# A change to a kernel

A Trainium2 kernel in raw Bass. Each change is traced through the code before it is run; then its result is given, and at the end why.

## The inputs

From the reference program:

~~~python
D_MODEL = 1024
BATCH = 1
SEQ = 256
DEPTH = 1
DEC_BATCH = 8
DEC_SEQ = 4
PAST_LEN = 1024
PAGE_SIZE = 128
ATTN_WIDTH = D_MODEL // 2
SSM_WIDTH = D_MODEL - ATTN_WIDTH
HEAD_DIM = 64
N_HEADS = ATTN_WIDTH // HEAD_DIM
DILATED_GROUPS = ((128, 1), (512, 4), (2048, 16))
MAX_WINDOW = max(w for w, _ in DILATED_GROUPS)
SSM_GROUP = 16
N_SSM_GROUPS = SSM_WIDTH // SSM_GROUP
SSM_STATE = 64
MIX_IN = 3 * ATTN_WIDTH + SSM_WIDTH
N_EXPERTS = 32
TOP_K = 4
D_FF = D_MODEL
SWIGLU_LIMIT = 7.0
SWIGLU_ALPHA = 1.702
MOE_BLOCK = 128
RMS_EPS = 1e-5
NEG_INF = -1e30
kernel_name = "hymba_dilated_s5_moe_step"
~~~

The reference program's inputs, by name, type and shape:

~~~text
x_prompt: float32 [1, 256, 1024]
x_sample: float32 [8, 4, 1024]
cache_k: float32 [1, 8, 1024, 8, 64]
cache_v: float32 [1, 8, 1024, 8, 64]
state_ssm_re: float32 [1, 8, 32, 64]
state_ssm_im: float32 [1, 8, 32, 64]
norm_mix_g: float32 [1, 1024]
w_in: float32 [1, 1024, 2048]
attn_out_norm_g: float32 [1, 512]
ssm_a_re: float32 [1, 32, 64]
ssm_a_im: float32 [1, 32, 64]
ssm_log_dt: float32 [1, 32]
ssm_b_re: float32 [1, 32, 64, 16]
ssm_b_im: float32 [1, 32, 64, 16]
ssm_c_re: float32 [1, 32, 16, 64]
ssm_c_im: float32 [1, 32, 16, 64]
ssm_d: float32 [1, 32, 16]
w_glu: float32 [1, 512, 512]
b_glu: float32 [1, 512]
ssm_out_norm_g: float32 [1, 512]
w_out: float32 [1, 1024, 1024]
norm_ffn_g: float32 [1, 1024]
w_router: float32 [1, 1024, 32]
b_router: float32 [1, 32]
w_moe1: float32 [1, 32, 1024, 2048]
b_moe1: float32 [1, 32, 2048]
w_moe2: float32 [1, 32, 1024, 1024]
b_moe2: float32 [1, 32, 1024]
norm_final_g: float32 [1024]
~~~

## The kernel

This version passes the check below. Parts that the changes do not touch are left out, as marked.

~~~python
from contextlib import ExitStack
import numpy as np
import concourse.bass as bass
from concourse import mybir
F32 = mybir.dt.float32
I32 = mybir.dt.int32
U32 = mybir.dt.uint32
ALU = mybir.AluOpType
ACT = mybir.ActivationFunctionType
AX = mybir.AxisListType.X
P = 128
D = 1024
J = D // P
SEQ, NB, NSEQ = 256, 8, 4
NS = NB * NSEQ
NTOK = SEQ + NS
TILES = [(0, P), (P, P), (SEQ, NS)]
# ... lines 18 to 22 left out
CAP = 32
NQ = D // (P // CAP)
CHUNKS = -(-NTOK // CAP)
NI = 16
HALF = SEQ // 2
# ... lines 28 to 86 left out
def decoder_step(nc, I, O):
    with ExitStack() as ctx:
# ... lines 89 to 93 left out
        tmp = sb("tmp", [P, 4096])
# ... lines 95 to 115 left out
        accT = sb("accT", [P, J, NTOK])
        uni = sb("uni", [P, 9440])
        qkvu = uni[:, 0:16 * NTOK].rearrange("p (c t) -> p c t", c=16)
        kT4 = accT[:, :, :].rearrange("p c t -> p (c t)")[:, 0:2048].rearrange("p (c n) -> p c n", c=4)
        kT1 = kv[:, 6 * 2560:6 * 2560 + 640].rearrange("p (c n) -> p c n", c=4)
        xn = uni[:, 0:3 * D].rearrange("p (t d) -> p t d", t=3)
        e_tab = uni[:, 4608:8704].rearrange("p (r i t) -> p r i t", r=2, i=NI)
        h = uni[:, 0:3072].rearrange("p (t d) -> p t d", t=3)
        at = [3072]
        def moe_buf(n):
            at[0] += n
            return uni[:, at[0] - n:at[0]]
# ... lines 128 to 140 left out
        b1_rows = uni[:, 6464:6464 + 512]
        e_tmp = tmp[:, 0:2048].rearrange("p (a i t) -> p a i t", a=2, i=NI)
        scb = uni[:, 4608:5376].rearrange("p (b n) -> p b n", b=2)
        prb = uni[:, 5376:6144].rearrange("p (b n) -> p b n", b=2)
        ptb = uni[:, 6144:6912].rearrange("p (b n) -> p b n", b=2)
        smp = tmp[:, 0:512].rearrange("p (a n) -> p a n", a=4)
        s_s = tmp[:, 0:672]
        p_s = [tmp[:, 672:1344], tmp[:, 1344:2016]]
        p_T = tmp[:, 2016:2784]
        qz = tmp[:, 2784:3808].rearrange("p (c b n) -> p c b n", c=4, b=NB)
        o_s = [tmp[:, 672:1184], tmp[:, 0:512]]
# ... lines 152 to 155 left out
        mixer = sb("mixer", [P, 8 * NTOK])
        yS = mixer[:, 0:4 * NTOK].rearrange("p (c t) -> p c t", c=4)
        aT = mixer[:, 4 * NTOK:].rearrange("p (c t) -> p c t", c=4)
        w_glu = sb("w_glu", [P, 4, 512])
        slots = [ring_w[:, n, :] for n in range(8)]
        slots += [kvr_flat[:, 0:2048], tmp[:, 0:2048], tmp[:, 2048:4096], w_glu.rearrange("p j n -> p (j n)"), mixer[:, 0:2048]]
        slots += [ring_w[:, n, :] for n in range(8, NPIECE)]
        slots += [uni[:, 7392:9440], accT.rearrange("p c t -> p (c t)")[:, 0:2048]]
        slots = [flat.rearrange("p (m n) -> p m n", m=2) for flat in slots] + [late_slot]
        par = sb("par", [P, 256])
        ld = sb("ld", [P, 4])
        prm = low_buf(24 * NI).rearrange("p (k i) -> p k i", k=24)
        PA_LR, PA_LI, PA_RD, PA_TH, PA_R, PA_C, PA_S, PA_AR, PA_AI, PA_FR, PA_FI = range(11)
        s5 = ring[:, 4:6, :].rearrange("p s n -> p (s n)")
        s5_at = [0]
        def s5_buf(n):
            s5_at[0] += n
            return s5[:, s5_at[0] - n:s5_at[0]]
        xb = tmp[:, 2048:3072].rearrange("p (r n) -> p r n", r=2)
        cnat = tmp[:, 3072:4096].rearrange("p (r b n) -> p r b n", r=2, b=4)
        bT = s5_buf(1024).rearrange("p (r n) -> p r n", r=2)
        cT = s5_buf(1024).rearrange("p (r n) -> p r n", r=2)
        h0row = sb("h0row", [P, 2, P])
# ... lines 179 to 194 stand in the diff
        bro = sb("bro", [P, NEXP])
        ones = sb("ones", [P, P])
        kvg = uni[:, 6912:8064]
        sqa = uni[:, 4608:5760].rearrange("p (b t) -> p b t", b=4)
        sqs = uni[:, 8064:9216].rearrange("p (b t) -> p b t", b=4)
        sums = uni[:, 5760:6336].rearrange("p (a t) -> p a t", a=2)
        lgT = uni[:, 4608:4608 + NTOK]
# ... lines 202 to 216 left out
        ps = ctx.enter_context(nc.psum_tensor("ps", [P, 8, 512], F32))
        names = """x con prm win0 win1 wglu wout late gff kload0 kload1 vload0 vload1 vload2 vload3 out ss ms
            rt xn dt prmT exps red xT_ps xT_d xT_a proj proj_ev bT_ps bT bu bu_used bus_ps
            hlo g1 hhi yps bus hs ysps yS_ready kvr_ps kvr qbd s_ps nm ex pn pt_ps pt o_ps aT kt_ps ktA ktD kown
            nms exs pns pts_ps pts pv aTs sto_ps sto hfin gel1 gel2 gg glu_ps glu sq sqA ssq mix mixa zero mask lgT lgs
# ... lines 222 to 228 stand in the diff
        def bc(ap, shape):
            return ap.broadcast_to(shape)
# ... lines 231 to 236 stand in the diff
        def landed(turn, k):
            return s_w[(NPIECE * turn + k) % NSLOT]
        def loads(turn, k):
            return 16 * ((NPIECE * turn + k) // NSLOT + 1)
        def piece(e, k):
# ... lines 242 to 248 left out
        def run_experts(eng, block_of, named=False):
            done = eng.alloc_register()
            eng.reg_mov(done, 0)
            def expert(turn, e, before):
                count = eng.value_load(cnt[0:1, bass.ds(e, 1)], min_val=1, max_val=NTOK)
                name = expert_at(eng, e) if named else None
                with eng.Fori(0, 2 * CAP, CAP) as p:
                    with eng.If(count > p):
                        with eng.Fori(p, 2 * p + CAP, CAP) as o:
                            with eng.If(count > 2 * o - p):
                                with eng.Fori(2 * o - p, 6 * o - 4 * p + CAP, CAP) as c:
                                    with eng.If(count > c):
                                        n = eng.snap(done, min_val=0, max_val=NEXP * CHUNKS)
                                        first = nc.s_assert_within(c, 0, CHUNKS * CAP - CAP, skip_runtime_bounds_check_because="p, o, c of the three loops give 0; 1, 2; 3 to 8 times CAP")
                                        block_of(n, turn, name, before, first)
# ... lines 264 to 271 left out
        def _(sp):
# ... lines 273 to 275 left out
            def small(dst, src):
                sp.dma_start(dst, src).then_inc(S["prm"], 16)
# ... lines 278 to 280 left out
            with nc.allow_non_contiguous_dma(reason="parameters of a few hundred words"):
                sp.dma_start(gmx, I["norm_mix_g"][0].rearrange("(p j) -> p j", j=J)).then_inc(S["gmx"], 16)
                small(ld[0:NI, 0:2], I["ssm_log_dt"][0].rearrange("(i g) -> i g", g=2))
                small(par[0:NI, 0:P], I["ssm_a_re"][0].rearrange("(i g) n -> i (g n)", g=2))
                small(par[0:NI, P:2 * P], I["ssm_a_im"][0].rearrange("(i g) n -> i (g n)", g=2))
                for r, nm in enumerate(("state_ssm_re", "state_ssm_im")):
                    small(h0row[:, r, :], I[nm][0].rearrange("b (i g) n -> (b i) (g n)", g=2))
                for r, nm in enumerate(("ssm_b_re", "ssm_b_im")):
                    small(bnat[:, r, :].rearrange("p (i c) -> p i c", i=NI), I[nm][0].rearrange("(i g) n c -> (g n) i c", g=2))
# ... lines 290 to 325 left out
            sp.wait_ge(S["hfin"], 1)
# ... lines 327 to 338 left out
            for r, nm in enumerate(("re_p", "im_p")):
                sp.dma_start(O[nm].rearrange("a b (i g) n -> (a b i) (g n)", g=2), st_out[0:NI, r, :]).then_inc(S["out"], 16)
            for r, nm in enumerate(("re_s", "im_s")):
                sp.dma_start(O[nm].rearrange("a b (i g) n -> (a b i) (g n)", g=2), st_out[:, 2 + r, :]).then_inc(S["out"], 16)
# ... lines 343 to 373 left out
            def refill(turn, following, k, ahead):
                if k < NPIECE - 1:
                    sp.wait_ge(S["w_used"], ahead * (NPIECE - 1) + (k + 1))
# ... lines 377 to 383 left out
            sp.wait_ge(S["blks"], 1)
# ... lines 385 to 405 left out
        def _(pool):
            chain = [0]
            def link(ins):
                chain[0] += 1
                ins.then_inc(S["chain_p"], 1)
                pool.wait_ge(S["chain_p"], chain[0])
# ... lines 412 to 415 left out
            pool.wait_ge(S["exps"], 1)
            link(pool.tensor_copy(e_tab[:, 0, :, 0:1], prm[:, PA_C, :].unsqueeze(2)))
            link(pool.tensor_copy(e_tab[:, 1, :, 0:1], prm[:, PA_S, :].unsqueeze(2)))
            for level in range(4):
                m = 1 << level
                re, im = e_tab[:, 0, :, 0:m], e_tab[:, 1, :, 0:m]
                cr = bc(e_tab[:, 0, :, m - 1:m], [P, NI, m])
                ci = bc(e_tab[:, 1, :, m - 1:m], [P, NI, m])
# ... lines 424 to 426 left out
                link(tt(e_tab[:, 0, :, m:2 * m], t1, t2, ALU.subtract))
                link(tt(t1, re, ci, ALU.mult))
                link(tt(t2, im, cr, ALU.mult))
                ins = tt(e_tab[:, 1, :, m:2 * m], t1, t2, ALU.add)
# ... lines 431 to 434 left out
            ar, ai = (bc(prm[:, n, :].unsqueeze(2), [P, NI, NB]) for n in (PA_AR, PA_AI))
            hv = hs[:, :, :, :].rearrange("p r i (b t) -> p r i b t", t=NSEQ)
            buv = bus.rearrange("p (i r b t) -> p r i b t", i=NI, r=2, t=NSEQ)
            h0v = h0[:, :, :].rearrange("p r (b i) -> p r i b", b=NB)
            def tq(n):
                return smp[:, n, :].rearrange("p (i b) -> p i b", i=NI)
            def sample_step(t):
                pr, pi = (h0v[:, 0], h0v[:, 1]) if t == 0 else (hv[:, 0, :, :, t - 1], hv[:, 1, :, :, t - 1])
                tt(tq(0), pr, ar, ALU.mult)
                tt(tq(1), pi, ai, ALU.mult)
                tt(tq(2), pi, ar, ALU.mult)
                link(tt(tq(3), pr, ai, ALU.mult))
                link(tt(tq(0), tq(0), tq(1), ALU.subtract))
                link(tt(tq(2), tq(2), tq(3), ALU.add))
# ... lines 449 to 456 stand in the diff
                        q = qkvu[:, c, SEQ:].rearrange("p (b t) -> p b t", t=NSEQ).unsqueeze(2)
# ... lines 458 to 484 stand in the diff
            pool.wait_ge(S["ssq"], 1)
            pool.memset(y, 0.0).then_inc(S["y"], 1)
            pool.memset(selT, 0.0).then_inc(S["selT"], 1)
            pool.memset(selg, 0.0).then_inc(S["selg"], 1)
# ... lines 489 to 492 left out
        def _(act):
# ... lines 494 to 496 left out
            act.wait_ge(S["init"], 1)
# ... lines 498 to 502 left out
            def features_out(j):
                act.wait_ge(S["xT_ps"], j + 1)
                A(accT[:, j, :], ps[:, 4 + j % 4, 0:NTOK], ACT.Copy, scale=gmx[:, j:j + 1]).then_inc(S["xT_a"], 1)
            act.wait_ge(S["prm"], 16 * NPRM)
            A(ld[0:NI, 0:2], ld[0:NI, 0:2], ACT.Exp).then_inc(S["dt"], 1)
            act.wait_ge(S["gmx"], 16)
            features_out(1)
            features_out(3)
            act.wait_ge(S["red"], 1)
            A(prm[:, PA_R, :], prm[:, PA_RD, :], ACT.Exp)
            act.wait_ge(S["red"], 2)
            A(prm[:, PA_C, :], prm[:, 11, :], ACT.Sin)
# ... lines 515 to 529 stand in the diff
                a, t = divmod(n, 3)
                rows = TILES[t][1]
                act.wait_ge(S["kvr_ps"], n + 1)
                A(kv_rows[0:rows, a, t, :], ps[0:rows, 4 + n % 2, :], ACT.Copy).then_inc(S["kvr"], 1)
            def key_tile(n):
# ... lines 535 to 537 left out
                A(keys_to(n), ps[:, 4 + n % 2, :].rearrange("p (c n) -> p c n", c=4), ACT.Copy).then_inc(S["ktA"], 1)
# ... lines 539 to 550 left out
            def prompt_out(hh):
                act.wait_ge(S["pt_ps"], hh + 1)
                A(ptb[:, hh % 2, :], ps[:, 6 + hh % 2, 0:3 * P], ACT.Copy).then_inc(S["pt"], 1)
            def probs_out(half):
                act.wait_ge(S["pts_ps"], half + 1)
                A(p_T[:, 0:512], ps[:, 0, :], ACT.Copy)
                A(p_T[:, 512:640], ps[:, 1, 0:P], ACT.Copy)
                A(p_T[0:NS, 640:768], ps[0:NS, 1, P:2 * P], ACT.Copy).then_inc(S["pts"], 1)
            def rows_of(half):
                act.wait_ge(S["pv"], half + 1)
                A(o_s[half], ps[:, 2, :], ACT.Copy).then_inc(S["o_ev"], 1)
            for b in range(4):
                keys_out(b)
            prompt_exp(0)
            key_tile(20)
            prompt_exp(1)
            key_tile(22)
            key_tile(24)
            for hh in range(H):
                prompt_out(hh)
                if hh == 0:
                    sample_exp(0)
                elif hh == 1:
                    probs_out(0)
                elif 3 <= hh <= 5:
                    keys_out(hh + 2)
                if hh == 4:
                    rows_of(0)
                if hh + 2 < H:
# ... lines 580 to 585 left out
            A(kvg, kvg, ACT.Sigmoid, scale=G_A).then_inc(S["gel2"], 1)
            rows_of(1)
            act.wait_ge(S["sto_ps"], 1)
            A(st_out[0:NI, 0:2, :], ps[0:NI, 1, 0:2 * P].rearrange("p (r n) -> p r n", r=2), ACT.Copy)
            A(st_out[:, 2:4, :], ps[:, 1, 2 * P:4 * P].rearrange("p (r n) -> p r n", r=2), ACT.Copy).then_inc(S["sto"], 1)
            for b in range(4):
                act.wait_ge(S["glu_ps"], b + 1)
                A(kvb[:, b, :], ps[:, 4 + b, 0:NTOK], ACT.Sigmoid, bias=bgl[:, b:b + 1]).then_inc(S["glu"], 1)
# ... lines 594 to 600 left out
            def early_out(jj):
                act.wait_ge(S["hT_ps"], jj + 1)
                A(accT[:, 2 * jj:2 * jj + 2, 0:P], pairs(jj)[:, :, 0:P], ACT.Copy)
                A(accT[:, 2 * jj:2 * jj + 2, SEQ:], pairs(jj)[:, :, P:P + NS], ACT.Copy).then_inc(S["xT_a"], 1)
# ... lines 605 to 617 left out
            A(accT[:, 0:4, P:2 * P], ps[:, 4, :].rearrange("p (a n) -> p a n", a=4), ACT.Copy).then_inc(S["xT_a"], 1)
            act.wait_ge(S["hT_ps"], 6)
            act.wait_ge(S["hs3"], 1)
            for t, (_, n) in enumerate(TILES):
                ins = A(h[0:n, t, :], h[0:n, t, :], ACT.Copy, scale=st[0:n, 54 + t:55 + t])
# ... lines 623 to 626 left out
            A(gT[0:2 * NEXP, :], ps[0:2 * NEXP, 6, 0:P], ACT.Copy)
            A(gT[2 * NEXP:, 0:NS], ps[2 * NEXP:3 * NEXP, 6, 0:NS], ACT.Copy).then_inc(S["gT"], 1)
            def act_pass(n, turn, e, before, first):
                act.wait_ge(S["glin"], n + 1)
                A(sig, glu_b, ACT.Sigmoid, scale=ALPHA).then_inc(S["sgm"], 1)
                act.wait_ge(S["selT_ps"], n + 1)
                A(selT, ps[:, 5, 0:3 * P], ACT.Copy).then_inc(S["selT"], 1)
                act.wait_ge(S["out_ps"], n + 1)
                A(y, ps[:, 7, 0:NQ], ACT.Copy).then_inc(S["y"], 1)
# ... lines 636 to 646 left out
        def _(dve):
            chain = [0]
            def link(ins):
                chain[0] += 1
                ins.then_inc(S["chain_v"], 1)
                dve.wait_ge(S["chain_v"], chain[0])
            tt, ts, stt = dve.tensor_tensor, dve.tensor_scalar, dve.scalar_tensor_tensor
            dve.memset(ones[:, :], 1.0)
            dve.memset(xb[:, :, :], 0.0)
            dve.memset(st[:, :], 1.0).then_inc(S["init"], 1)
# ... lines 657 to 663 left out
            dve.wait_ge(S["prm"], 16 * NPRM)
            dve.wait_ge(S["dt"], 1)
            dtb = bc(ld[0:NI, 0:2].unsqueeze(2), [NI, 2, 64])
            tt(st_out[0:NI, 0, :].rearrange("p (g n) -> p g n", g=2), par[0:NI, 0:P].rearrange("p (g n) -> p g n", g=2), dtb, ALU.mult)
            tt(st_out[0:NI, 1, :].rearrange("p (g n) -> p g n", g=2), par[0:NI, P:2 * P].rearrange("p (g n) -> p g n", g=2), dtb, ALU.mult).then_inc(S["xn"], 1)
            dve.wait_ge(S["gmx"], 16)
            def features_out(j):
                dve.wait_ge(S["xT_ps"], j + 1)
                ts(accT[:, j, :], ps[:, 4 + j % 4, 0:NTOK], gmx[:, j:j + 1], None, ALU.mult).then_inc(S["xT_d"], 1)
            features_out(0)
            features_out(2)
            dve.wait_ge(S["prmT"], 1)
            dve.tensor_copy(prm[:, 0:4, :], ps[:, 0, 0:64].rearrange("p (a i) -> p a i", a=4)).then_inc(S["red"], 1)
            dve.wait_ge(S["red"], 1)
            link(ts(prm[:, 11, :], prm[:, PA_TH, :], TWO_PI / 4, None, ALU.add))
            link(dve.tensor_copy(prm[:, 12, :], prm[:, PA_TH, :]))
            two = prm[:, 11:13, :]
            kk = prm[:, 13:15, :]
            link(ts(kk, two, 1.0 / TWO_PI, ROUND, ALU.mult, ALU.add))
            link(ts(kk, kk, -ROUND, None, ALU.add))
            link(stt(two, kk, -TP_HI, two, ALU.mult, ALU.add))
            link(stt(two, kk, -TP_LO, two, ALU.mult, ALU.add))
# ... lines 686 to 688 left out
            dve.wait_ge(S["prmT"], 2)
            link(dve.tensor_copy(h0[:, :, :], ps[:, 1, 0:2 * P].rearrange("p (r n) -> p r n", r=2)))
            dve.wait_ge(S["con"], 16)
            gm4 = bc(gmask.unsqueeze(1), [P, 4, P])
            tt(cT[:, 0, :].rearrange("p (b n) -> p b n", b=4), ps[:, 2, :].rearrange("p (b n) -> p b n", b=4), gm4, ALU.mult)
            stt(cT[:, 1, :].rearrange("p (b n) -> p b n", b=4), ps[:, 3, :].rearrange("p (b n) -> p b n", b=4), -1.0, gm4, ALU.mult, ALU.mult).then_inc(S["xn"], 1)
            dve.wait_ge(S["exps"], 1)
            q = lambda n: prm[:, n, :]
            tt(q(PA_AR), q(PA_R), q(PA_C), ALU.mult)
            link(tt(q(PA_AI), q(PA_R), q(PA_S), ALU.mult))
# ... lines 699 to 705 left out
            tt(q(20), q(PA_AI), q(PA_LR), ALU.mult)
            link(tt(q(21), q(15), q(PA_LI), ALU.mult))
            tt(q(18), q(18), q(19), ALU.add)
            link(tt(q(20), q(20), q(21), ALU.subtract))
            tt(q(PA_FR), q(18), q(16), ALU.mult)
# ... lines 711 to 718 stand in the diff
            link(tt(s4(1), v3(0), fi, ALU.mult))
            for g in range(2):
                rows = slice(64 * g, 64 * g + 64)
                dst = lambda r: xb[rows, r, :].rearrange("p (i g c) -> p i g c", i=NI, g=2)[:, :, g, :]
                tt(dst(0), s3(0)[rows], s3(1)[rows], ALU.subtract)
                ins = tt(dst(1), s4(0)[rows], s4(1)[rows], ALU.add)
            ins.then_inc(S["xn"], 1)
            def angle_level(level):
                m = 1 << level
                re, im = e_tab[:, 0, :, 0:m], e_tab[:, 1, :, 0:m]
                cr, ci = (bc(e_tab[:, r, :, m - 1:m], [P, NI, m]) for r in range(2))
                t1, t2 = (e_tmp_v[:, a].rearrange("p (i t) -> p i t", i=NI)[:, :, 0:m] for a in range(2))
# ... lines 731 to 735 left out
                tt(e_tab[:, 0, :, m:2 * m], t1, t2, ALU.subtract)
                return tt(e_tab[:, 1, :, m:2 * m], t3, t4, ALU.add)
            dve.wait_ge(S["xn"], 4)
            dve.wait_ge(S["etab_p"], 1)
            link(angle_level(4))
            link(angle_level(5))
# ... lines 742 to 781 stand in the diff
                dve.tensor_copy(aT[:, hp, 0:SEQ], ps[:, 3, 0:SEQ]).then_inc(S["aT"], 1)
            def prompt_maxima(hh):
                b = hh % 2
                dve.wait_ge(S["s_ps"], hh + 1)
                link(stt(scb[:, b, :], ps[:, 6 + b, 0:3 * P], SCALE, con[:, C_BP:C_BP + 3 * P], ALU.mult, ALU.add))
# ... lines 787 to 795 left out
            def sample_maxima(half):
# ... lines 797 to 799 left out
                stt(s_s[:, 0:512], ps[:, 0, :], SCALE, con[:, C_BS:C_BS + 512], ALU.mult, ALU.add)
                at = C_BS + 512 + 160 * half
                link(stt(s_s[:, 512:672], ps[:, 1, 0:160], SCALE, con[:, at:at + 160], ALU.mult, ALU.add))
# ... lines 803 to 816 left out
            for hh in range(H):
# ... lines 818 to 827 left out
                            key_tile(n)
                if hh in (3, 5):
                    pair_out((hh - 3) // 2)
                if hh == 6:
                    sample_maxima(1)
                if hh == 7:
                    pair_out(2)
                if hh == 0:
                    sample_maxima(0)
                    dve.wait_ge(S["ysps"], 1)
                    for blk in range(4):
                        ins = stt(yS[:, blk, SEQ:], qkvu[:, 12 + blk, SEQ:], dsk[:, blk:blk + 1], ps[:, 2, NS * blk:NS * blk + NS], ALU.mult, ALU.add)
                    ins.then_inc(S["ysv"], 1)
                    dve.wait_ge(S["ysv"], 1)
                if hh == 2:
                    link(tt(kvg, yf, yf, ALU.mult))
# ... lines 844 to 853 left out
            for half in range(2):
                for g in range(2):
                    rows = slice(64 * g, 64 * g + 64)
                    dst = aT[rows, :, SEQ + 16 * half:SEQ + 16 * half + 16].rearrange("p c (b t) -> p c b t", t=NSEQ)
                    dve.tensor_copy(dst, sel_o[rows, half, :, :, g, :]).then_inc(S["aTs"], 1)
            dve.wait_ge(S["sqA"], 1)
            dve.wait_ge(S["aTs"], 4)
            tt(aT[:, :, :], aT[:, :, :], bc(gat.unsqueeze(2), [P, 4, NTOK]), ALU.mult).then_inc(S["mixa"], 1)
            dve.tensor_reduce(sums[:, 0, :], sqa.rearrange("p b t -> p t b"), AX, ALU.add)
            for b in range(4):
                dve.wait_ge(S["glu"], b + 1)
                link(tt(sqs[:, b, :], yS[:, b, :], kvb[:, b, :], ALU.mult))
                stt(kvb[:, b, :], yS[:, b, :], gss[:, b:b + 1], kvb[:, b, :], ALU.mult, ALU.mult).then_inc(S["mix"], 1)
# ... lines 867 to 874 left out
            for k, t in enumerate(SERVED):
                n = TILES[t][1]
                dve.wait_ge(S["wo_ps"], k + 1)
                if t == 2:
                    for a in range(2):
                        for c in range(2):
                            q = 64 * a + 32 * c
                            xv = x[0:n, t, 512 * c:512 * c + 512]
                            ins = stt(xv, ps[q:q + n, 4, :], st[0:n, 42 + 2 * t + a:43 + 2 * t + a], xv, ALU.mult, ALU.add)
# ... lines 884 to 886 left out
                else:
                    b0 = 4 * t
                    xv = x[0:n, t, :].rearrange("p (a n) -> p a n", a=2)
                    link(stt(xv, ps[0:n, b0:b0 + 2, :], st[0:n, 42 + 2 * t:43 + 2 * t], xv, ALU.mult, ALU.add))
                    stt(xv, ps[0:n, b0 + 2:b0 + 4, :], st[0:n, 43 + 2 * t:44 + 2 * t], xv, ALU.mult, ALU.add).then_inc(S["x2"], 1)
# ... lines 892 to 905 left out
            dve.tensor_copy(lgT, ps[:, 5, 0:NTOK]).then_inc(S["lgs"], 1)
# ... lines 907 to 919 left out
            tt(es, lg, bc(top[:, :, 0:1], [P, 3, NEXP]), ALU.subtract).then_inc(S["rout"], 1)
# ... lines 921 to 928 left out
            tt(es, es, bc(top[:, :, 25:26], [P, 3, NEXP]), ALU.mult).then_inc(S["gates"], 1)
# ... lines 930 to 952 left out
            ts(blk_n[:, :], nblk[:, 1, :], -1.0, None, ALU.add).then_inc(S["blks"], 1)
# ... lines 954 to 957 left out
            def gating(n):
# ... lines 959 to 963 left out
                stt(lin, lin, 1.0, glu_b, ALU.add, ALU.mult).then_inc(S["swc"], 1)
# ... lines 965 to 969 left out
            def dve_pass(n, turn, e, before, first):
# ... lines 971 to 976 left out
                dve.tensor_copy(pick, bc(stack[:, bass.ds(e, 1)], [P, CAP])).then_inc(S["pick"], 1)
# ... lines 978 to 983 left out
                for q in range(P // CAP):
                    rows = slice(CAP * q, CAP * q + CAP)
# ... lines 986 to 1002 left out
            for t in range(2):
                by_quarter = lambda rows: rows.rearrange("p (q n) -> p q n", q=4)
                stt(by_quarter(x[:, t, :]), ps[:, 0:4, NQ * t:NQ * t + NQ], st[:, 66 + t:67 + t], by_quarter(g_last), ALU.mult, ALU.mult).then_inc(S["yfin"], 1)
            stt(y_quarter, ps[:, 4, 0:NQ], st[:, 68:69], g_quarter, ALU.mult, ALU.mult).then_inc(S["yfin"], 1)
        @block.tensor
        def _(pe):
            mm, tp = pe.matmul, pe.transpose
# ... lines 1010 to 1019 left out
            pe.wait_ge(S["prm"], 16 * NPRM)
            pe.wait_ge(S["xn"], 2)
            for a, src in enumerate((par[0:NI, 0:P], par[0:NI, P:2 * P], st_out[0:NI, 0, :], st_out[0:NI, 1, :])):
                ins = tp(ps[:, 0, NI * a:NI * a + NI], src, ident[0:NI, 0:NI])
            ins.then_inc(S["prmT"], 1)
# ... lines 1025 to 1030 left out
            ins.then_inc(S["prmT"], 1)
            blocks = [12, 13, 14, 15] + list(range(12))
            def project(n):
                c = blocks[n]
                if n == 0:
                    pe.wait_ge(S["win0"], 16)
                    pe.wait_ge(S["xT_a"], 4)
                    pe.wait_ge(S["xT_d"], 4)
                if n == 4:
                    pe.wait_ge(S["win1"], 48)
                if n >= 2:
                    pe.wait_ge(S["proj_ev"], n - 1)
                for j in range(J):
                    ins = mm(ps[:, 4 + n % 2, 0:NTOK], w_in[:, c // 4, j, P * (c % 4):P * (c % 4) + P], accT[:, j, :],
                             start=(j == 0), stop=(j == J - 1))
                ins.then_inc(S["proj"], 1)
            for n in range(3):
                project(n)
            pe.wait_ge(S["xn"], 4)
            for r in range(2):
                for b in range(4):
                    ins = tp(ps[:, r, P * b:P * b + P], xb[:, r, P * b:P * b + P], ident)
            ins.then_inc(S["bT_ps"], 1)
# ... lines 1054 to 1066 stand in the diff
                    rows, blk = slice(32 * (i % 4), 32 * (i % 4) + 32), i // 4
                    for r in range(2):
# ... lines 1069 to 1085 stand in the diff
                t0, rows = TILES[t]
                if n == 0:
                    pe.wait_ge(S["proj_ev"], 16)
                if n >= 2:
                    pe.wait_ge(S["kvr"], n - 1)
                for b in range(4):
                    ins = tp(ps[0:rows, 4 + n % 2, P * b:P * b + P], qkvu[:, 4 + 4 * a + b, t0:t0 + rows], ident)
# ... lines 1093 to 1099 left out
            def keys(b):
                pe.wait_ge(S[f"kload{b % 2}"], 80 * (b // 2 + 1))
                if b == 0:
                    pe.wait_ge(S["kvr"], 6)
                for n in range(5 * b, 5 * b + 5):
                    if n >= 2:
                        keys_evicted(n - 1)
                    for hp in range(4):
                        at = 512 * (n % 5) + P * hp
                        ins = tp(ps[:, 4 + n % 2, P * hp:P * hp + P], k_cache[:, b % 2, at:at + P], ident)
                    ins.then_inc(S["kt_ps"], 1)
            def scores(b):
                keys_evicted(5 * b + 4)
                keys_evicted(5 * b + 5)
                if b == 0:
                    pe.wait_ge(S["qbd"], 1)
                    pe.wait_ge(S["kown"], 1)
                if b == 4:
                    pe.wait_ge(S["pts"], 1)
                for hp in range(4):
                    mm(ps[32 * hp:32 * hp + 32, 0, :], qz[:, hp, b, :], kT4[:, hp, :], start=(b % 4 == 0), stop=(b % 4 == 3), skip_group_check=True)
                for hp in range(4):
                    ins = mm(ps[32 * hp:32 * hp + 32, 1, 0:P + NS], qz[:, hp, b, :], kT1[:, hp, :], start=(b % 4 == 0), stop=(b % 4 == 3),
                             skip_group_check=True)
                ins.then_inc(S["sc"], 1)
            def probs(half):
                pe.wait_ge(S["pns"], half + 1)
                by_batch = ident.rearrange("p (h b n) -> p b h n", h=4, b=4)
                for rt in range(5):
                    mm(ps[:, rt // 4, P * (rt % 4):P * (rt % 4) + P], p_s[half][:, P * rt:P * rt + P], by_batch, start=True, stop=True)
                mm(ps[0:NS, 1, P:2 * P], p_s[half][:, 640:672], by_batch, start=True, stop=True).then_inc(S["pts_ps"], 1)
            def values(half):
# ... lines 1132 to 1138 left out
                for rt in range(5):
                    for b4 in range(4):
                        mm(ps[32 * b4:32 * b4 + 32, 2, :], p_T[:, P * rt + 32 * b4:P * rt + 32 * b4 + 32], v_cache[:, b4, 512 * rt:512 * rt + 512],
                           start=(rt == 0), stop=False, skip_group_check=True)
                for b4 in range(4):
# ... lines 1144 to 1167 stand in the diff
                    pe.wait_ge(S["pt"], hh - 1)
                mm(ps[:, 6 + b, 0:P], qkvu[rows, hp, 0:P], qkvu[rows, 4 + hp, 0:P], start=True, stop=True)
                mm(ps[:, 6 + b, P:3 * P], qkvu[rows, hp, P:SEQ], qkvu[rows, 4 + hp, 0:SEQ], start=True, stop=True).then_inc(S["s_ps"], 1)
            def prompt_transposes(hh):
                b = hh % 2
# ... lines 1173 to 1176 left out
            def prompt_values(hh):
                b, hp, rows = hh % 2, hh // 2, slice(64 * (hh % 2), 64 * (hh % 2) + 64)
                pe.wait_ge(S["pt"], hh + 1)
                if hh == 0:
                    pe.wait_ge(S["yS_ready"], 4)
                elif b == 0:
# ... lines 1183 to 1189 stand in the diff
            pe.wait_ge(S["yS_ready"], 3)
            for i in range(NI):
                blk, q = i // 4, 32 * (i % 4)
                for r in range(2):
                    ins = mm(ps[q:q + 32, 2, NS * blk:NS * blk + NS], cT[:, r, P * blk + q:P * blk + q + 32], hs[:, r, i, :],
                             start=(r == 0), stop=(r == 1), skip_group_check=True)
            ins.then_inc(S["ysps"], 1)
            keys(4)
            for hh in range(H):
# ... lines 1199 to 1201 left out
                elif hh == 2:
                    scores(4)
                    values(0)
                elif 3 <= hh <= 5:
                    keys(hh + 2)
                elif hh == 7:
# ... lines 1208 to 1210 left out
                if 3 <= hh <= 5:
                    scores(hh + 2)
# ... lines 1213 to 1216 left out
            pe.wait_ge(S["hfin"], 1)
            for r in range(2):
                tp(ps[0:NI, 1, P * r:P * r + P], hf[:, r, :], ident)
                ins = tp(ps[:, 1, SEQ + P * r:SEQ + P * r + P], sf[:, r, :], ident)
# ... lines 1221 to 1223 left out
            def glu_block(ob):
                for kb in range(4):
                    ins = mm(ps[:, 4 + ob, 0:NTOK], w_glu[:, kb, P * ob:P * ob + P], yS[:, kb, :], start=(kb == 0), stop=(kb == 3))
# ... lines 1227 to 1229 left out
            for half in range(2):
                for hp in range(4):
                    own = ident.rearrange("p (b r) -> p b r", b=4)[:, :, 8 * hp:8 * hp + 8]
                    at = P * half + 32 * hp
                    ins = mm(ps[:, 0, at:at + 32], o_s[half][:, P * hp:P * hp + P], own, start=True, stop=True)
# ... lines 1235 to 1240 left out
            for kb in range(4):
                pe.wait_ge(S["mix"], kb + 1)
                for a, src in enumerate((aT, kvb)):
                    for c in range(2):
                        q = 64 * a + 32 * c
                        ins = mm(ps[q:q + 32, 4, :], src[:, kb, SEQ:], w_out[:, 4 * a + kb, 512 * c:512 * c + 512],
                                 start=(kb == 0), stop=(kb == 3), skip_group_check=True)
            ins.then_inc(S["wo_ps"], 1)
            def mixed_rows(t, a):
                t0, src = TILES[t][0], (aT, kvb)[a]
                for kb in range(4):
                    for c in range(2):
                        ins = mm(ps[:, 4 * t + 2 * a + c, :], src[:, kb, t0:t0 + P], w_out[:, 4 * a + kb, 512 * c:512 * c + 512],
# ... lines 1254 to 1319 left out
            mm(ps[:, 7, 192:256], ones[0:NEXP, :], put[:, 2:4, :], start=True, stop=True).then_inc(S["gT_ps"], 1)
# ... lines 1321 to 1357 left out
            def pe_pass(n, turn, e, before, first):
                def first_product(k):
                    pe.wait_ge(landed(turn, k), before + loads(turn, k))
                    for q in range(4):
                        ins = mm(hidden(q), xe[:, k % 2, quarter(k // 2)], slot(turn, k)[:, :, NQ * q:NQ * q + NQ], start=False, stop=(k == 7),
                                 skip_group_check=True)
# ... lines 1364 to 1372 left out
                for k in range(8):
# ... lines 1374 to 1376 left out
                    else:
                        ins.then_inc(S["w_used"], 1)
                pe.wait_ge(S["y"], n + 1)
                sum_back(0)
                sum_back(1).then_inc(S["w_used"], 1)
# ... lines 1382 to 1392 left out
                for k in range(8, NPIECE):
# ... lines 1394 to 1396 left out
                    else:
                        ins.then_inc(S["w_used"], 1)
# ... lines 1399 to 1426 left out
    arrays, ins, outs = {}, {}, {}
# ... lines 1428 to 1430 left out
        ins[name] = nc.dram_tensor(f"in_{name}_dram", a.shape, _mybir.dt.from_np(a.dtype), kind="ExternalInput").ap()
# ... lines 1432 to 1436 left out
~~~

## The check

Each version is built for the chip and then run in the instruction-level simulator with its race detector on. The run must end, and the outputs must be finite and agree with the reference within bounds. A version can fail by a data race, a semaphore race, a deadlock, NaN or inf, wrong values, a read of memory that it has not written, or a refusal by the build. The simulator fills memory that was never written with NaN and refuses most reads of bytes that still belong to an earlier tile.

## Change 1, to the kernel above

~~~diff
--- before.py
+++ after.py
@@ -179,16 +179,18 @@
         h0 = s5_buf(256).rearrange("p (r n) -> p r n", r=2)
         hs = s5_buf(1024).rearrange("p (r i n) -> p r i n", r=2, i=NI)
         e_tmp_v = s5[:, s5_at[0]:s5_at[0] + 2048].rearrange("p (a n) -> p a n", a=2)
-        ssm_a = s5_buf(512).rearrange("p (a t) -> p a t", a=4)
-        ssm_b = s5_buf(512).rearrange("p (a t) -> p a t", a=4)
-        ssm_g = s5_buf(1024).rearrange("p (b r a t) -> p b r a t", b=2, r=2, a=2)
-        ssm_h = s5_buf(1024).rearrange("p (b r t) -> p b r t", b=2, r=2)
-        ssm_p = s5_buf(512).rearrange("p (a t) -> p a t", a=4)
+        ssm_a = s5_buf(1024)
+        ssm_b = s5_buf(1024)
+        ssm_lo = s5_buf(512)
+        ssm_hi = s5_buf(1024).rearrange("p (b n) -> p b n", b=2)
+        ssm_h = tmp[:, 512:2560].rearrange("p (b i r t) -> p b i r t", b=2, i=2, r=2)
+        ssm_p = mixer[:, 4 * NTOK:4 * NTOK + 1024].rearrange("p (m i r t) -> p m i r t", m=2, i=2, r=2)
         bus = s5_buf(1024)
         bnat = bus[:, 0:512].rearrange("p (r n) -> p r n", r=2)
         hf = sb("hf", [P, 2, NI])
         sf = h0row
         st_out = sb("st_out", [P, 4, P])
+        decay = [uni[:, 8704:9216], st_out[:, :, :].rearrange("p a n -> p (a n)")]
         wr = low_buf(J * NEXP).rearrange("p (j e) -> p j e", j=J)
         vec = sb("vec", [P, 64])
         gmx, dsk, bgl, gat, gss = (vec[:, 0:8], vec[:, 8:12], vec[:, 12:16], vec[:, 16:20], vec[:, 20:24])
@@ -222,7 +224,7 @@
             wo_ps x2 ss3 ms3 rt3 hs3 h hT_ps lg rout gates posps cntr gT_ps gT chain_v chain_p
             gex ysv b2 etab_p etab_v gmx con_rest sc osel o_ev yfin
             sel selg pick gath xs xeT_ps xe hid glin sgm swc midr selT_ps selT mt_ps mt out_ps y comb
-            w_used init blks""".split()
+            w_used init blks dec""".split()
         S = {n: sem("s_" + n) for n in names}
         s_w = [sem(f"s_w{k}") for k in range(NSLOT)]
         NPRM = 11
@@ -231,6 +233,11 @@
         def keys_to(n):
             rt = n % 5
             return kT4[:, :, P * rt:P * rt + P] if rt < 4 else kT1[:, :, 0:P]
+        NPAIR = NI // 2
+        def angles(pair, r):
+            return bc(e_tab[:, r, 2 * pair:2 * pair + 2, :].unsqueeze(2), [P, 2, 2, HALF])
+        def parts(flat):
+            return flat.rearrange("p (i r t) -> p i r t", i=2, r=2)
         block = ctx.enter_context(nc.Block())
         def slot(turn, k):
             return slots[(NPIECE * turn + k) % NSLOT]
@@ -449,8 +456,8 @@
                 tt(hv[:, 0, :, :, t], tq(0), buv[:, 0, :, :, t], ALU.add)
                 link(tt(hv[:, 1, :, :, t], tq(2), buv[:, 1, :, :, t], ALU.add))
             pool.wait_ge(S["etab_v"], 1)
-            for i in range(NI):
-                if i == 5:
+            for pair in range(NPAIR):
+                if pair == 3:
                     pool.wait_ge(S["proj_ev"], 8)
                     pool.wait_ge(S["con_rest"], 16)
                     for c in range(4):
@@ -458,27 +465,24 @@
                         ins = tt(qz[:, c].rearrange("p b (k t) -> p b k t", t=NSEQ), bc(q, [P, NB, 8, NSEQ]),
                                  bc(qmask.unsqueeze(3), [P, NB, 8, NSEQ]), ALU.mult)
                     ins.then_inc(S["qbd"], 1)
-                if i in (6, 8, 10, 12):
+                if 3 <= pair <= 6:
                     pool.wait_ge(S["bus"], 1)
-                    sample_step((i - 6) // 2)
-                if i == 12:
+                    sample_step(pair - 3)
+                if pair == 6:
                     pool.tensor_copy(sf[:, :, :].rearrange("p r (b i) -> p r i b", b=NB), hv[:, :, :, :, NSEQ - 1]).then_inc(S["hs"], 1)
-                b = i % 2
-                er, ei = e_tab[:, 0, i, :], e_tab[:, 1, i, :]
-                pool.wait_ge(S["g1"], i + 1)
-                if i >= 1:
-                    pool.wait_ge(S["hhi"], i)
-                if i >= 2:
-                    pool.wait_ge(S["yps"], i - 1)
-                gr, gi = ssm_g[:, b, 0, 1, :], ssm_g[:, b, 1, 1, :]
-                tt(ssm_p[:, 0, :], gr, er, ALU.mult)
-                tt(ssm_p[:, 1, :], gi, er, ALU.mult)
-                tt(ssm_p[:, 2, :], gi, ei, ALU.mult)
-                link(tt(ssm_p[:, 3, :], gr, ei, ALU.mult))
-                tt(ssm_h[:, b, 0, HALF:], ssm_p[:, 0, :], ssm_p[:, 2, :], ALU.subtract)
-                tt(ssm_h[:, b, 1, HALF:], ssm_p[:, 1, :], ssm_p[:, 3, :], ALU.add).then_inc(S["hhi"], 1)
-                pool.wait_ge(S["hhi"], i + 1)
-                ins = pool.tensor_copy(hf[:, :, i:i + 1], ssm_h[:, b, :, SEQ - 1:SEQ])
+                b = pair % 2
+                pool.wait_ge(S["g1"], pair + 1)
+                if pair >= 1:
+                    pool.wait_ge(S["hhi"], pair)
+                if pair >= 2:
+                    pool.wait_ge(S["yps"], pair - 1)
+                g = parts(ssm_hi[:, b, :])
+                tt(ssm_p[:, 0], g, angles(pair, 0), ALU.mult)
+                link(tt(ssm_p[:, 1], g, angles(pair, 1), ALU.mult))
+                tt(ssm_h[:, b, :, 0, HALF:], ssm_p[:, 0, :, 0, :], ssm_p[:, 1, :, 1, :], ALU.subtract)
+                tt(ssm_h[:, b, :, 1, HALF:], ssm_p[:, 0, :, 1, :], ssm_p[:, 1, :, 0, :], ALU.add).then_inc(S["hhi"], 1)
+                pool.wait_ge(S["hhi"], pair + 1)
+                ins = pool.tensor_copy(hf[:, :, 2 * pair:2 * pair + 2].rearrange("p r i -> p i r"), ssm_h[:, b, :, :, SEQ - 1])
             ins.then_inc(S["hfin"], 1)
             pool.wait_ge(S["glu_ps"], 4)
             pool.memset(h[:, 2, :], 0.0).then_inc(S["zero"], 1)
@@ -515,15 +519,31 @@
             A(prm[:, PA_S, :], prm[:, 12, :], ACT.Sin).then_inc(S["exps"], 1)
             features_out(5)
             features_out(7)
+            def decays(pair):
+                if pair < 2:
+                    act.wait_ge(S["exps"], 1)
+                    act.wait_ge(S["prmT"], 1)
+                else:
+                    act.wait_ge(S["g1"], pair - 1)
+                d = parts(decay[pair % 2])
+                A(d[:, :, :, 0], bc(ones[:, 0:2].unsqueeze(1), [P, 2, 2]), ACT.Copy, scale=0.0)
+                for k in range(2):
+                    ins = A(d[:, k, :, 1:], bc(ones[:, 1:].unsqueeze(1), [P, 2, HALF - 1]), ACT.Copy, scale=prm[:, PA_R, 2 * pair + k:2 * pair + k + 1])
+                ins.then_inc(S["dec"], 1)
             for n, c in enumerate([12, 13, 14, 15] + list(range(12))):
                 if n == 3:
                     act.wait_ge(S["bT_ps"], 1)
                     A(bT[:, :, :], ps[:, 0:2, :], ACT.Copy).then_inc(S["bT"], 1)
                 act.wait_ge(S["proj"], n + 1)
                 A(qkvu[:, c, :], ps[:, 4 + n % 2, 0:NTOK], ACT.Copy).then_inc(S["proj_ev"], 1)
+                if n in (3, 4):
+                    decays(n - 3)
+                if n >= 6 and n % 2 == 0:
+                    decays(n // 2 - 1)
                 if n == 4:
                     act.wait_ge(S["bus_ps"], 1)
                     A(bus.rearrange("p (k n c) -> p n k c", k=4, n=4), ps[:, 0:4, 0:256].rearrange("p n (k c) -> p n k c", k=4), ACT.Copy).then_inc(S["bus"], 1)
+            decays(7)
             act.wait_ge(S["proj_ev"], 16)
             A(kT1[:, :, P:P + NS], qkvu[:, 4:8, SEQ:], ACT.Copy).then_inc(S["kown"], 1)
             for n in range(6):
@@ -711,8 +731,8 @@
             link(tt(q(PA_FI), q(20), q(16), ALU.mult))
             v3 = lambda r: bnat[:, r, :].rearrange("p (i c) -> p i c", i=NI)
             fr, fi = (bc(q(n).unsqueeze(2), [P, NI, 16]) for n in (PA_FR, PA_FI))
-            s3 = lambda n: ssm_a[:, 2 * n:2 * n + 2, :].rearrange("p a t -> p (a t)").rearrange("p (i c) -> p i c", i=NI)
-            s4 = lambda n: ssm_b[:, 2 * n:2 * n + 2, :].rearrange("p a t -> p (a t)").rearrange("p (i c) -> p i c", i=NI)
+            s3 = lambda n: ssm_a[:, 256 * n:256 * n + 256].rearrange("p (i c) -> p i c", i=NI)
+            s4 = lambda n: ssm_b[:, 256 * n:256 * n + 256].rearrange("p (i c) -> p i c", i=NI)
             tt(s3(0), v3(0), fr, ALU.mult)
             tt(s3(1), v3(1), fi, ALU.mult)
             tt(s4(0), v3(1), fr, ALU.mult)
@@ -742,40 +762,46 @@
             angle_level(6).then_inc(S["etab_v"], 1)
             dve.wait_ge(S["late"], 16 * 5)
             dve.wait_ge(S["etab_v"], 1)
-            for i in range(NI):
-                b = i % 2
-                er, ei = e_tab[:, 0, i, :], e_tab[:, 1, i, :]
-                buf = ps[:, 6 + b, :].rearrange("p (r t) -> p r t", r=4)
-                dve.wait_ge(S["bu"], i + 1)
-                if i >= 1:
-                    dve.wait_ge(S["g1"], i)
-                tt(ssm_a[:, :, :], buf, bc(er.unsqueeze(1), [P, 4, HALF]), ALU.mult)
-                tt(ssm_b[:, 0:2, :], buf[:, 2:4, :], bc(ei.unsqueeze(1), [P, 2, HALF]), ALU.mult)
-                tt(ssm_b[:, 2:4, :], buf[:, 0:2, :], bc(ei.unsqueeze(1), [P, 2, HALF]), ALU.mult).then_inc(S["bu_used"], 1)
-                dve.wait_ge(S["bu_used"], i + 1)
-                tt(ssm_a[:, 0:2, :], ssm_a[:, 0:2, :], ssm_b[:, 0:2, :], ALU.add)
-                link(tt(ssm_a[:, 2:4, :], ssm_a[:, 2:4, :], ssm_b[:, 2:4, :], ALU.subtract))
-                decay = bc(prm[:, PA_R, i:i + 1], [P, HALF])
-                if i >= 2:
-                    dve.wait_ge(S["hhi"], i - 1)
-                    dve.wait_ge(S["yps"], i - 1)
-                dve.tensor_tensor_scan(ssm_g[:, b, 0, 0, :], decay, ssm_a[:, 0, :], 0.0, ALU.mult, ALU.add)
-                link(dve.tensor_tensor_scan(ssm_g[:, b, 1, 0, :], decay, ssm_a[:, 2, :], 0.0, ALU.mult, ALU.add))
-                gr, gi = ssm_g[:, b, 0, 0, :], ssm_g[:, b, 1, 0, :]
-                tt(ssm_b[:, 0, :], gr, er, ALU.mult)
-                tt(ssm_b[:, 1, :], gi, er, ALU.mult)
-                tt(ssm_b[:, 2, :], gi, ei, ALU.mult)
-                link(tt(ssm_b[:, 3, :], gr, ei, ALU.mult))
-                tt(ssm_h[:, b, 0, 0:HALF], ssm_b[:, 0, :], ssm_b[:, 2, :], ALU.subtract)
-                tt(ssm_h[:, b, 1, 0:HALF], ssm_b[:, 1, :], ssm_b[:, 3, :], ALU.add).then_inc(S["hlo"], 1)
-                dve.wait_ge(S["hlo"], i + 1)
-                dve.tensor_tensor_scan(ssm_g[:, b, 0, 1, :], decay, ssm_a[:, 1, :], ssm_h[:, b, 0, HALF - 1:HALF], ALU.mult, ALU.add)
-                dve.tensor_tensor_scan(ssm_g[:, b, 1, 1, :], decay, ssm_a[:, 3, :], ssm_h[:, b, 1, HALF - 1:HALF], ALU.mult, ALU.add).then_inc(S["g1"], 1)
-                if i % 4 == 1 and i >= 4:
-                    blk = i // 4 - 1
-                    dve.wait_ge(S["yps"], 4 * (blk + 1))
+            by_half = ssm_a.rearrange("p (a i r t) -> p a i r t", a=2, i=2, r=2)
+            turned = ssm_b.rearrange("p (a i r t) -> p a i r t", a=2, i=2, r=2)
+            back = ssm_b.rearrange("p (m i r t) -> p m i r t", m=2, i=2, r=2)
+            def part(halves, r):
+                return halves[:, :, :, r, :].rearrange("p a i t -> p i a t")
+            for pair in range(NPAIR):
+                b = pair % 2
+                driven = ps[:, 6:8, :].rearrange("p i (r a t) -> p i r a t", r=2, a=2)
+                er, ei = angles(pair, 0), angles(pair, 1)
+                dve.wait_ge(S["bu"], pair + 1)
+                if pair >= 1:
+                    dve.wait_ge(S["g1"], pair)
+                for r in range(2):
+                    tt(part(by_half, r), driven[:, :, r], er, ALU.mult)
+                for r in range(2):
+                    ins = tt(part(turned, r), driven[:, :, 1 - r], ei, ALU.mult)
+                ins.then_inc(S["bu_used"], 1)
+                dve.wait_ge(S["bu_used"], pair + 1)
+                tt(by_half[:, :, :, 0, :], by_half[:, :, :, 0, :], turned[:, :, :, 0, :], ALU.add)
+                link(tt(by_half[:, :, :, 1, :], by_half[:, :, :, 1, :], turned[:, :, :, 1, :], ALU.subtract))
+                if pair >= 2:
+                    dve.wait_ge(S["hhi"], pair - 1)
+                    dve.wait_ge(S["yps"], pair - 1)
+                dve.wait_ge(S["dec"], pair + 1)
+                link(dve.tensor_tensor_scan(ssm_lo, decay[b], ssm_a[:, 0:512], 0.0, ALU.mult, ALU.add))
+                tt(back[:, 0], parts(ssm_lo), er, ALU.mult)
+                link(tt(back[:, 1], parts(ssm_lo), ei, ALU.mult))
+                tt(ssm_h[:, b, :, 0, 0:HALF], back[:, 0, :, 0, :], back[:, 1, :, 1, :], ALU.subtract)
+                tt(ssm_h[:, b, :, 1, 0:HALF], back[:, 0, :, 1, :], back[:, 1, :, 0, :], ALU.add).then_inc(S["hlo"], 1)
+                dve.wait_ge(S["hlo"], pair + 1)
+                for k in range(2):
+                    first = by_half[:, 1, k, :, 0]
+                    ins = stt(first, ssm_h[:, b, k, :, HALF - 1], prm[:, PA_R, 2 * pair + k:2 * pair + k + 1], first, ALU.mult, ALU.add)
+                link(ins)
+                dve.tensor_tensor_scan(ssm_hi[:, b, :], decay[b], ssm_a[:, 512:1024], 0.0, ALU.mult, ALU.add).then_inc(S["g1"], 1)
+                if pair % 2 and pair >= 3:
+                    blk = pair // 2 - 1
+                    dve.wait_ge(S["yps"], 2 * (blk + 1))
                     stt(yS[:, blk, 0:SEQ], qkvu[:, 12 + blk, 0:SEQ], dsk[:, blk:blk + 1], ps[:, 2 + blk % 2, 0:SEQ], ALU.mult, ALU.add).then_inc(S["yS_ready"], 1)
-            dve.wait_ge(S["yps"], NI)
+            dve.wait_ge(S["yps"], NPAIR)
             stt(yS[:, 3, 0:SEQ], qkvu[:, 15, 0:SEQ], dsk[:, 3:4], ps[:, 3, 0:SEQ], ALU.mult, ALU.add).then_inc(S["yS_ready"], 1)
             def pair_out(hp):
                 dve.wait_ge(S["o_ps"], 2 * hp + 2)
@@ -1054,13 +1080,13 @@
             project(3)
             pe.wait_ge(S["bT"], 1)
             pe.wait_ge(S["proj_ev"], 4)
-            def bu(i):
-                rows = slice(32 * (i % 4), 32 * (i % 4) + 32)
-                blk = i // 4
-                if i >= 2:
-                    pe.wait_ge(S["bu_used"], i - 1)
+            def bu(pair):
+                if pair >= 1:
+                    pe.wait_ge(S["bu_used"], pair)
                 for r in range(2):
-                    ins = mm(ps[:, 6 + i % 2, SEQ * r:SEQ * r + SEQ], bT[rows, r, P * blk:P * blk + P], qkvu[rows, 12 + blk, 0:SEQ], start=True, stop=True)
+                    for i in (2 * pair, 2 * pair + 1):
+                        rows, blk = slice(32 * (i % 4), 32 * (i % 4) + 32), i // 4
+                        ins = mm(ps[:, 6 + i % 2, SEQ * r:SEQ * r + SEQ], bT[rows, r, P * blk:P * blk + P], qkvu[rows, 12 + blk, 0:SEQ], start=True, stop=True)
                 ins.then_inc(S["bu"], 1)
             def bu_samples():
                 for i in range(NI):
@@ -1069,17 +1095,19 @@
                         at = 64 * blk + NS * r
                         ins = mm(ps[:, i % 4, at:at + NS], bT[rows, r, P * blk:P * blk + P], qkvu[rows, 12 + blk, SEQ:], start=True, stop=True)
                 ins.then_inc(S["bus_ps"], 1)
-            def c_h(i):
-                blk, q = i // 4, 32 * (i % 4)
-                if blk >= 2 and i % 4 == 0:
+            def c_h(pair):
+                blk = pair // 2
+                if blk >= 2 and pair % 2 == 0:
                     pe.wait_ge(S["yS_ready"], blk - 1)
-                if i == 0:
+                if pair == 0:
                     pe.wait_ge(S["bus"], 1)
-                pe.wait_ge(S["hlo"], i + 1)
-                pe.wait_ge(S["hhi"], i + 1)
+                pe.wait_ge(S["hlo"], pair + 1)
+                pe.wait_ge(S["hhi"], pair + 1)
                 for r in range(2):
-                    ins = mm(ps[q:q + 32, 2 + blk % 2, 0:SEQ], cT[:, r, P * blk + q:P * blk + q + 32], ssm_h[:, i % 2, r, :],
-                             start=(r == 0), stop=(r == 1), skip_group_check=True)
+                    for k in range(2):
+                        q = 32 * (2 * (pair % 2) + k)
+                        ins = mm(ps[q:q + 32, 2 + blk % 2, 0:SEQ], cT[:, r, P * blk + q:P * blk + q + 32], ssm_h[:, pair % 2, k, r, :],
+                                 start=(r == 0), stop=(r == 1), skip_group_check=True)
                 ins.then_inc(S["yps"], 1)
             def kv_tokens(n):
                 a, t = divmod(n, 3)
@@ -1144,24 +1172,32 @@
                     ins = mm(ps[32 * b4:32 * b4 + 32, 2, :], p_T[0:NS, 640 + 32 * b4:672 + 32 * b4], kv_rows[0:NS, 1, 2, :], start=False, stop=True, skip_group_check=True)
                 ins.then_inc(S["pv"], 1)
             bu(0)
-            bu(1)
             bu_samples()
             project(4)
             project(5)
-            for i in range(1, NI):
-                if i + 1 < NI:
-                    bu(i + 1)
-                if i <= 10:
-                    project(5 + i)
-                elif i == 11:
+            for pair in range(1, NPAIR):
+                if pair <= 5:
+                    project(4 + 2 * pair)
+                elif pair == 6:
                     for n in range(6):
                         kv_tokens(n)
                 else:
-                    keys(i - 12)
-                c_h(i - 1)
-                if i >= 12:
-                    scores(i - 12)
-            c_h(NI - 1)
+                    keys(1)
+                bu(pair)
+                if pair <= 5:
+                    project(5 + 2 * pair)
+                elif pair == 6:
+                    keys(0)
+                else:
+                    scores(1)
+                    keys(2)
+                c_h(pair - 1)
+                if pair == 6:
+                    scores(0)
+            scores(2)
+            keys(3)
+            scores(3)
+            c_h(NPAIR - 1)
             def prompt_scores(hh):
                 b, hp, rows = hh % 2, hh // 2, slice(64 * (hh % 2), 64 * (hh % 2) + 64)
                 if hh >= 2:
@@ -1183,7 +1219,7 @@
                     pe.wait_ge(S["aT"], hp)
                 mm(ps[rows, 3, 0:SEQ], kv_rows[:, 1, 0, 64 * hh:64 * hh + 64], ptb[:, b, 0:SEQ], start=True, stop=False, skip_group_check=True)
                 mm(ps[rows, 3, P:SEQ], kv_rows[:, 1, 1, 64 * hh:64 * hh + 64], ptb[:, b, SEQ:], start=False, stop=True, skip_group_check=True).then_inc(S["o_ps"], 1)
-            pe.wait_ge(S["bu_used"], NI)
+            pe.wait_ge(S["bu_used"], NPAIR)
             prompt_scores(0)
             prompt_scores(1)
             pe.wait_ge(S["hs"], 1)
~~~

### Trace

1. Hunks in order.
- Buffers: `ssm_a`, `ssm_b` 1024 words each, `ssm_lo` 512, `ssm_hi` 1024. `ssm_h` moves to `tmp[:, 512:2560]`, `ssm_p` to `mixer[:, 1152:2176]`, `decay` to `uni[:, 8704:9216]` and `st_out`.
- Names: semaphore `dec`, helpers `angles`, `parts`.
- Pool loop: 8 pairs; waits on `g1`, `hhi`, `yps`; `hf` gets two columns a trip.
- ACT: `decays(pair)` between projection evictions.
- DVE: `s3`/`s4` slices; pair loop with 512-long scans; `yS` on odd pairs.
- PE: `bu(pair)` in banks 6 and 7, `c_h(pair)` in banks 2/3, new order of `project`, `kv_tokens`, `keys`, `scores`; final `bu_used` wait is `NPAIR`.

2. Size of s5. Before `ssm_a` the offset is 1024+1024+256+1024 = 3328. Old tail: 512+512+1024+1024+512+1024 = 4608. New: 1024+1024+512+1024+1024 = 4608. Both end at 7936, and `bus` stays at 6912. `e_tmp_v` covers 3328:5376, over `ssm_a`, `ssm_b`; DVE uses it before the loop and waits `etab_v`. Closed.

3. Decay buffers. `e_tab` ends at 8704, so `decay[0]` is clear of it; `qkvu` ends at 4608. `decay[1]` overwrites the `st_out` rows that PE transposes for `prmT`; `act.wait_ge(S["prmT"], 1)` orders that. Pair 2 rewrites `decay[0]` after `g1` >= 1, which follows both scans of pair 0. Pair 7 waits `g1` >= 6, after pair 5. `ones` is written before `init`, `PA_R` before `exps`. `dec` reaches pair+1 once the fill is complete. The later `st_out` eviction follows `sto_ps`, behind PE's `hfin` wait. Closed.

4. Scan values. Data is laid out (a, i, r, t); `ssm_a[:, 0:512]` is half 0, four sequences of 128. Zero decay at t=0 of each gives 0*state + x, so rows do not leak. For half 1, `first = h[HALF-1]*R + first` replaces the old initial value. `link(ins)` precedes the scan. Rotation: r=0 adds `driven[1]*ei`, r=1 subtracts `driven[0]*ei`, as before. `driven[:, :, r]` is [P,2,2,128] and `angles` broadcasts [P,2,1,128] to it; three free dims fit. GpSimd operands are all SBUF. Values agree.

5. PSUM. `bu` pair 0 writes i=0 to bank 6 and i=1 to bank 7; the two row tiles never share a bank. Pair 1 waits `bu_used` >= 1, pair 7 waits 7, so no PE write meets a DVE read. In `c_h`, k=0 and k=1 use separate quadrants, so by the Trainium skill's PSUM page the second `start=True` clears only its own quadrant's bits. c_h(4) into bank 2 waits `yS_ready` >= 1, c_h(6) into bank 3 waits 2. Closed.

6. Could the ACT/PE/DVE cycle lock? Trip 0: `decays(0)` and `decays(1)` need only `exps`, `prmT`; `bu(0)` has gone out. n=6 waits `g1` >= 1: DVE pair 0 needs `bu` 1 and `dec` 1, both available. n=8 waits 2: `bu(1)` precedes `project(7)`. n=12 waits 4: `bu(3)` precedes `project(11)`, and `yps` >= 2 comes from c_h(1) in PE trip 2. `decays(7)` waits 6: `bu(5)` is in trip 5, and `yps` >= 4 comes from c_h(3) in trip 4. Then `kown` and `kvr` let trip 6 go on. DVE pair 7 wants `yps` >= 6 (c_h(5), trip 6), then 8 after the last c_h. Pool pair 3 wants `proj_ev` 8, for which PE issues project(7) in trip 1. No cycle.

7. Keys order: keys(0), scores(0), keys(1), scores(1), keys(2), scores(2), keys(3), scores(3). Each overwrite of `kT4` follows a later transpose, and PE matmuls complete in order. Banks 4/5 are gated by `keys_evicted`. Closed on the printed lines.

8. New home of `ssm_h`, start. `e_tmp` is `tmp[:, 0:2048]`: DVE waits `etab_p` first. `xb` is 2048:3072 and overlaps 2048:2560; its transposes precede `bT_ps`, ACT's `bT`, PE's wait on `bT`, then `bu(0)`. DVE waits `bu`. `smp` ends at 512. Closed. The pair p+2 low-half writes touch t < 128, while the `hf` copy reads t = 255, so they are disjoint; Pool's own high-half write waits on links issued later.

9. `ssm_h`, end. After its loop DVE waits `yps` >= 8, which implies `hhi` 8 and c_h(7). `sample_maxima(0)` writes 0:672 and the probabilities land in `p_s[0]`, 672:1344, over buffer 0. The pair 6 copy there is older than pair 7's link. But does `hhi` 8 cover the last `hf` copy? Pool does `wait_ge(S["hhi"], pair + 1)` and only then `tensor_copy(hf..., ssm_h[:, b, :, :, SEQ - 1])`. For pair 7, b=1, it reads columns 1536+255+256k: 1791, 2047, 2303, 2559. Its only completion signal is `hfin`.

10. Who overwrites those words? `p_T` is `tmp[:, 2016:2784]`. `probs_out(0)` on ACT, at hh=1, writes 2016:2528 (over 2047 and 2303), then 2528:2656 (over 2559), after `pts_ps` >= 1 only. `pts_ps` comes from PE `probs(0)`, gated by `pns`, softmax work fed by `sc` and DVE. None of those needs `hfin`; PE's ordering with Pool comes from `hhi` 8 and `hs`, both earlier than the copy. The printed `hfin` waits are SP's and the PE one after the hh loop, so PE's comes too late. Before the change this copy read `ssm_h` in s5, not in `tmp`, so softmax scratch never met it.

11. Could SP carry the order? keys(4) waits `kload0` >= 240 ahead of the hh loop. If SP issued that load after `sp.wait_ge(S["hfin"], 1)`, the copy would be covered. SP's load lines are left out, so this stays open; no printed line supplies the edge.

12. `ssm_p` over `aT`: the first `aT` write (pair_out at hh=3) comes after `yps` 8, hence after Pool's last `ssm_p` reads. Closed.

13. Ranking. Only one fault stands: Pool's last read of `ssm_h` against ACT's first write of `p_T`, unordered on the printed lines. The time gap is wide, so values would probably be right, but a race detector needs an ordering edge. Forecast: a data race, with the hidden SP order as the main way to a pass.

Verdict before the run: it fails with a data race (chance of passing: 40 in 100).

### Result

The version failed with a data race.

~~~text
RaceCondition: Single-core race (core 0)
WRITE(tmp) without proper synchronization with prior op READ(tmp) which is Pool instruction #111, but this WRITE is only synchronized with Pool instructions through #110.
Prior Instruction I-1161 :  PL TensorCopy wait:S[s_hhi]>=8 out=[dt.float32@hf_set+14:[[32, 128], [1, 2], [16, 2]]] in=[dt.float32@tmp_set+1791:[[4096, 128], [256, 4]]]  update:S[s_hfin]++1
Current Instruction I-1360 : ACT Activation wait:S[s_pts_ps]>=1 out=[dt.float32@tmp_set+2016:[[4096, 128], [1, 512]]] in=[dt.float32@ps_set:[[4096, 128], [1, 512]], 0, 1, 0] func=ActivationFunctionType.Copy 
~~~

## Trying a fix

Steps 9 and 10 found it: Pool #111 is pair 7's `hf` copy, reading `tmp` from 1791 in steps of 256; instruction I-1360 is `probs_out(0)` writing 2016:2528 after `pts_ps` alone. A repair must make ACT wait for `hfin` before its first `p_T` write.

~~~diff
--- before.py
+++ after.py
@@ -573,4 +573,5 @@
                 A(ptb[:, hh % 2, :], ps[:, 6 + hh % 2, 0:3 * P], ACT.Copy).then_inc(S["pt"], 1)
             def probs_out(half):
+                act.wait_ge(S["hfin"], 1)
                 act.wait_ge(S["pts_ps"], half + 1)
                 A(p_T[:, 0:512], ps[:, 0, :], ACT.Copy)
~~~

`hfin` rises on the copy itself, so all three `p_T` writes follow it. Word 1791 lies in `p_s[1]`, likely first written by ACT after this wait. No deadlock is expected: Pool's pair 7 needs only `g1` 8, `yps` 6 and older counts, none fed by `probs_out`. The main risk is a second race behind this one, in left-out writers of `tmp`, `mixer` or the key ring. Chance of passing: 85 in 100.

The patched version passed the check.

The pass confirms that ACT's wait on `hfin` closes the reported race without a deadlock; the patched version was not run on a chip. The patch cures the fault: it places `probs_out(0)`, and what ACT issues after it, behind the copy, and leaves the new buffers as they are. "A repair must make ACT wait" is too narrow: PE could wait for `hfin` before `probs(0)`, whose `pts_ps` ACT awaits. That ACT first writes word 1791 remains a guess at left-out lines.

## Why change 1 failed

The rule comes from the message and the Trainium skill's page on the architecture: engines are ordered only by semaphores. Before the change `ssm_h` lay in `s5`, apart from the softmax scratch, so ACT needed no edge to the copy. On a chip nothing holds ACT back, and an overwritten word would corrupt the final SSM state. The copy is small and much softmax work precedes the write, so actual harm is unclear (not run).

The trace in hindsight. Steps 9 and 10 decided it, and their columns recount correctly. The result settles the doubt of step 11: the hidden SP lines gave ACT no edge past Pool #110. Step 10's path through `pns` rested partly on left-out lines, and the message bears it out. Step 9 set only `p_s[0]` against the copies; `p_s[1]`, 1344:2016, also covers column 1791 and was not examined. The s5 sum (4608), the `g1` waits and the deadlock trips recount correctly; the patched version's pass agrees with them.

To carry over. When a buffer moves into shared scratch, list every reader of it, including a small copy issued after the semaphore the others wait on, and check that each later writer of those words is ordered after that copy's completion, directly or through other waits.
